# Causal masking and state recurrence of the SSD mixer, constant layout, and pacing of the background adaLN sums

A Trainium2 kernel in Tile, reviewed for correctness before it was run.

## The reference

~~~python
import jax, jax.numpy as jnp
from jax import lax
import numpy as np
D_MODEL = 1024
BATCH = 1
SEQ = 512
DEPTH = 1
CHUNK = 64
POOL_WINDOWS = (2, 4, 8, 16)
N_POOL_GROUPS = len(POOL_WINDOWS)
POOL_WIDTH = D_MODEL // 2
POOL_GROUP_DIM = POOL_WIDTH // N_POOL_GROUPS
SSM_HEAD_DIM = 64
SSM_WIDTH = 3 * D_MODEL // 2
SSM_HEADS = SSM_WIDTH // SSM_HEAD_DIM
SSM_GROUPS = 4
SSM_STATE = 128
CONV_WIDTH = 4
MIX_WIDTH = POOL_WIDTH + SSM_WIDTH
CONV_CHANNELS = SSM_WIDTH + 2 * SSM_GROUPS * SSM_STATE
IN_PROJ_WIDTH = POOL_WIDTH + SSM_WIDTH + CONV_CHANNELS + SSM_HEADS
D_FF = 2816
FFN_RES_WEIGHT = 0.5
N_SUBLAYERS = 3
NORM_EPS = 1e-5
kernel_name = "hybrid_pool_ssd_macaron_adaln_block"
def rmsnorm(x, g):
    xf = x.astype(jnp.float32)
    y = xf * lax.rsqrt(jnp.mean(xf * xf, axis=-1, keepdims=True) + NORM_EPS)
    return (y * g.astype(jnp.float32)).astype(x.dtype)
def modulate(h, shift, scale):
    return h * (1.0 + scale[:, None, :]) + shift[:, None, :]
def swiglu(h, w_in, w_out):
    a, b = jnp.split(h @ w_in, 2, axis=-1)
    return (jax.nn.silu(a) * b) @ w_out
def pool_mixer(u, w_pool, pool_scale):
    b, s, _ = u.shape
    ug = u.reshape(b, s, N_POOL_GROUPS, POOL_GROUP_DIM).astype(jnp.float32)
    cs = jnp.cumsum(ug, axis=1)
    t = jnp.arange(s)
    means = []
    for gi, w in enumerate(POOL_WINDOWS):
        csg = cs[:, :, gi]
        lo = jnp.pad(csg, ((0, 0), (w, 0), (0, 0)))[:, :s]
        cnt = jnp.minimum(t + 1, w).astype(jnp.float32)[None, :, None]
        means.append((csg - lo) / cnt)
    pooled = (jnp.stack(means, axis=2) - ug).astype(u.dtype)
    mixed = jnp.einsum('bsgc,gcd->bsgd', pooled, w_pool)
    return mixed.reshape(b, s, POOL_WIDTH) * pool_scale
def causal_depthwise_conv(u, w, bias):
    ch = u.shape[-1]
    y = lax.conv_general_dilated(u, w[:, None, :].astype(u.dtype), window_strides=(1,),
                                 padding=[(CONV_WIDTH - 1, 0)],
                                 dimension_numbers=('NWC', 'WIO', 'NWC'),
                                 feature_group_count=ch)
    return y + bias
def segsum(a):
    L = a.shape[-1]
    cs = jnp.cumsum(a, axis=-1)
    diff = cs[..., :, None] - cs[..., None, :]
    mask = jnp.tril(jnp.ones((L, L), dtype=bool))
    return jnp.where(mask, diff, -jnp.inf)
def ssd_chunked(xs, dt, A, Bm, Cm):
    b, s, h, p = xs.shape
    g, n = Bm.shape[2], Bm.shape[3]
    r = h // g
    c = s // CHUNK
    xd = (xs.astype(jnp.float32) * dt[..., None]).reshape(b, c, CHUNK, g, r, p)
    a = (dt * A).reshape(b, c, CHUNK, g, r)
    a = jnp.moveaxis(a, 2, -1)
    Bc = Bm.astype(jnp.float32).reshape(b, c, CHUNK, g, n)
    Cc = Cm.astype(jnp.float32).reshape(b, c, CHUNK, g, n)
    a_cs = jnp.cumsum(a, axis=-1)
    scores = jnp.einsum('bclgn,bcmgn->bcglm', Cc, Bc)
    M = scores[:, :, :, None] * jnp.exp(segsum(a))
    y_diag = jnp.einsum('bcgrlm,bcmgrp->bclgrp', M, xd)
    decay_states = jnp.moveaxis(jnp.exp(a_cs[..., -1:] - a_cs), -1, 2)
    states = jnp.einsum('bcmgn,bcmgrp->bcgrpn', Bc, xd * decay_states[..., None])
    chunk_decay = jnp.exp(a_cs[..., -1])
    def step(carry, inp):
        st, dec = inp
        return carry * dec[..., None, None] + st, carry
    init = jnp.zeros((b, g, r, p, n), jnp.float32)
    _, prev = lax.scan(step, init, (jnp.moveaxis(states, 1, 0), jnp.moveaxis(chunk_decay, 1, 0)))
    prev = jnp.moveaxis(prev, 0, 1)
    decay_out = jnp.moveaxis(jnp.exp(a_cs), -1, 2)
    y_off = jnp.einsum('bclgn,bcgrpn->bclgrp', Cc, prev) * decay_out[..., None]
    return (y_diag + y_off).reshape(b, s, h, p)
def hybrid_mixer(h, w_in, w_pool, pool_scale, conv_w, conv_b, dt_bias, a_log, d_skip, ssm_norm_g, w_out):
    b, s, _ = h.shape
    proj = h @ w_in
    i0 = POOL_WIDTH
    i1 = i0 + SSM_WIDTH
    i2 = i1 + CONV_CHANNELS
    u_pool, z, xbc, dt_raw = jnp.split(proj, [i0, i1, i2], axis=-1)
    y_pool = pool_mixer(u_pool, w_pool, pool_scale)
    xbc = jax.nn.silu(causal_depthwise_conv(xbc, conv_w, conv_b))
    xs, Bm, Cm = jnp.split(xbc, [SSM_WIDTH, SSM_WIDTH + SSM_GROUPS * SSM_STATE], axis=-1)
    xs = xs.reshape(b, s, SSM_HEADS, SSM_HEAD_DIM)
    Bm = Bm.reshape(b, s, SSM_GROUPS, SSM_STATE)
    Cm = Cm.reshape(b, s, SSM_GROUPS, SSM_STATE)
    dt = jax.nn.softplus(dt_raw.astype(jnp.float32) + dt_bias.astype(jnp.float32))
    A = -jnp.exp(a_log.astype(jnp.float32))
    y = ssd_chunked(xs, dt, A, Bm, Cm) + d_skip.astype(jnp.float32)[:, None] * xs.astype(jnp.float32)
    y = y.reshape(b, s, SSM_WIDTH) * jax.nn.silu(z.astype(jnp.float32))
    yg = y.reshape(b, s, SSM_GROUPS, SSM_WIDTH // SSM_GROUPS)
    yg = yg * lax.rsqrt(jnp.mean(yg * yg, axis=-1, keepdims=True) + NORM_EPS)
    y_ssm = (yg.reshape(b, s, SSM_WIDTH) * ssm_norm_g.astype(jnp.float32)).astype(h.dtype)
    return jnp.concatenate([y_pool, y_ssm], axis=-1) @ w_out
def setup_inputs(seed: int = 0) -> dict:
    key = jax.random.key(seed)
    ks = jax.random.split(key, 24)
    f32 = jnp.float32
    nrm = lambda k, shape, scale: jax.random.normal(k, shape, f32) * scale
    dt0 = jnp.exp(jax.random.uniform(ks[14], (DEPTH, SSM_HEADS), f32, np.log(1e-3), np.log(1e-1)))
    return {
        "x": nrm(ks[0], (BATCH, SEQ, D_MODEL), 1.0),
        "c": nrm(ks[1], (BATCH, D_MODEL), 1.0),
        "w_ada": nrm(ks[2], (DEPTH, D_MODEL, N_SUBLAYERS * 3 * D_MODEL), 0.5 * D_MODEL ** -0.5),
        "b_ada": nrm(ks[3], (DEPTH, N_SUBLAYERS * 3 * D_MODEL), 0.01),
        "norm_g": 1.0 + nrm(ks[4], (DEPTH, N_SUBLAYERS, D_MODEL), 0.02),
        "ffn1_in": nrm(ks[5], (DEPTH, D_MODEL, 2 * D_FF), D_MODEL ** -0.5),
        "ffn1_out": nrm(ks[6], (DEPTH, D_FF, D_MODEL), D_FF ** -0.5),
        "w_in": nrm(ks[7], (DEPTH, D_MODEL, IN_PROJ_WIDTH), D_MODEL ** -0.5),
        "w_pool": nrm(ks[8], (DEPTH, N_POOL_GROUPS, POOL_GROUP_DIM, POOL_GROUP_DIM), POOL_GROUP_DIM ** -0.5),
        "pool_scale": 1.0 + nrm(ks[9], (DEPTH, POOL_WIDTH), 0.02),
        "conv_w": nrm(ks[10], (DEPTH, CONV_WIDTH, CONV_CHANNELS), CONV_WIDTH ** -0.5),
        "conv_b": nrm(ks[11], (DEPTH, CONV_CHANNELS), 0.01),
        "dt_bias": dt0 + jnp.log(-jnp.expm1(-dt0)),
        "a_log": jnp.log(jax.random.uniform(ks[12], (DEPTH, SSM_HEADS), f32, 1.0, 16.0)),
        "d_skip": 1.0 + nrm(ks[13], (DEPTH, SSM_HEADS), 0.1),
        "ssm_norm_g": 1.0 + nrm(ks[15], (DEPTH, SSM_WIDTH), 0.02),
        "w_out": nrm(ks[16], (DEPTH, MIX_WIDTH, D_MODEL), MIX_WIDTH ** -0.5),
        "ffn2_in": nrm(ks[17], (DEPTH, D_MODEL, 2 * D_FF), D_MODEL ** -0.5),
        "ffn2_out": nrm(ks[18], (DEPTH, D_FF, D_MODEL), D_FF ** -0.5),
        "final_g": 1.0 + nrm(ks[19], (D_MODEL,), 0.02),
    }
def reference(x, c, w_ada, b_ada, norm_g, ffn1_in, ffn1_out, w_in, w_pool, pool_scale, conv_w, conv_b,
              dt_bias, a_log, d_skip, ssm_norm_g, w_out, ffn2_in, ffn2_out, final_g):
    bsz = c.shape[0]
    for layer in range(DEPTH):
        mod = (jax.nn.silu(c) @ w_ada[layer] + b_ada[layer]).reshape(bsz, N_SUBLAYERS, 3, D_MODEL)
        shift, scale, gate = mod[:, :, 0], mod[:, :, 1], mod[:, :, 2]
        h = modulate(rmsnorm(x, norm_g[layer, 0]), shift[:, 0], scale[:, 0])
        x = x + FFN_RES_WEIGHT * gate[:, 0, None, :] * swiglu(h, ffn1_in[layer], ffn1_out[layer])
        h = modulate(rmsnorm(x, norm_g[layer, 1]), shift[:, 1], scale[:, 1])
        mix = hybrid_mixer(h, w_in[layer], w_pool[layer], pool_scale[layer], conv_w[layer], conv_b[layer],
                           dt_bias[layer], a_log[layer], d_skip[layer], ssm_norm_g[layer], w_out[layer])
        x = x + gate[:, 1, None, :] * mix
        h = modulate(rmsnorm(x, norm_g[layer, 2]), shift[:, 2], scale[:, 2])
        x = x + FFN_RES_WEIGHT * gate[:, 2, None, :] * swiglu(h, ffn2_in[layer], ffn2_out[layer])
    return rmsnorm(x, final_g)
_first_inputs = setup_inputs
def setup_inputs(seed=0):
    import zlib
    import numpy as np
    out = dict(_first_inputs(seed))
    spreads = {}
    factors = {'b_ada': 4.56,
     'norm_g': 6.261,
     'pool_scale': 25.795,
     'conv_b': 64.0,
     'd_skip': 26.32,
     'ssm_norm_g': 64.0,
     'final_g': 8.214}
    for name, (base, spread) in spreads.items():
        noise = np.random.default_rng([zlib.crc32(name.encode()), seed]).standard_normal(out[name].shape)
        drawn = base * np.exp(spread * noise) if base else spread * noise
        out[name] = __import__('jax').numpy.asarray(drawn.astype(out[name].dtype))
    for name, factor in factors.items():
        out[name] = (out[name] * factor).astype(out[name].dtype)
    return out
_drawn_inputs = setup_inputs
def setup_inputs(seed=0):
    import zlib
    import numpy as np
    out = dict(_drawn_inputs(seed))
    spreads = {}
    factors = {'pool_scale': 56.937,
     'd_skip': 45.957,
     'ssm_norm_g': 66.26,
     'final_g': 22.959,
     'ffn2_in': 5.563,
     'ffn2_out': 5.541}
    for name, (base, spread) in spreads.items():
        noise = np.random.default_rng([zlib.crc32(name.encode()), seed]).standard_normal(out[name].shape)
        drawn = base * np.exp(spread * noise) if base else spread * noise
        out[name] = __import__('jax').numpy.asarray(drawn.astype(out[name].dtype))
    for name, factor in factors.items():
        out[name] = (out[name] * factor).astype(out[name].dtype)
    return out
~~~

## The kernel before

This version passed the check below.

Parts that the change does not touch are left out, as marked.

~~~python
from contextlib import ExitStack
import numpy as np
import concourse.bass as bass
import concourse.tile as tile
from concourse import mybir
F32 = mybir.dt.float32
F32R = mybir.dt.float32r
I32 = mybir.dt.int32
AF = mybir.ActivationFunctionType
ALU = mybir.AluOpType
PSUM = bass.MemoryType.PSUM
P = 128
NT = 512
HT = 256
KD = 8
NPAIR = 22
PORTIONS = ((0, 4), (4, 8), (8, 12), (12, 16), (16, 22))
FIRST = {1: 4, 2: 2}
QUADS = {1: 8, 2: 5}
NHEAD = 24
NG = 4
NCHK = 4
EPS = 1e-5
LATE1 = 2
LATE2 = 2
MLATE = 5
SPREAD1, SPREAD2, SPREAD3 = 3.6, 1.8, 2.4
RING = 5
RAW = 3
HELD = 2
AHEAD = 3
NROW = 2
LOADS = 8
NBIG = 48
NSQ = 2
NTMP = 8
WARM = 24
WARM1 = 7
WARM2 = 4
BOOST = 2
SUMS_IN = 1
TURN = 7
FILL_IN = 6
SPREAD_IN = 4
LAST_KS = (10, 11, 12, 3, 2, 1, 0, 13, 14, 15)
ORDER = 'd0 B0 C0 x0 x1 x2 B1 z4 C1 x3 z5 x4 x5 B2 z6 C2 x6 z7 x7 x8 z8 z9 B3 C3 x9 z10 x10 x11 z11 p3 p2 p1 p0'
STARTS = (6, 9, 12.0, 13.25, 16.75, 18, 22, 24, 27, 29, 31, 33)
HEAD = 0.0
STAGES = (0.75, 2, 3, 4)
SUMS, NORM = 4.75, 6
EVAC = 1
DT = (1.5, 1.5, 2, 4)
POOLS = (36, 34, 33, 33)
FULL = (0, NT)
HALF_A, HALF_B = (0, HT), (HT, NT)
C_BADA = 0
C_NG = C_BADA + 72
C_FG = C_NG + 24
C_CW = C_FG + 8
C_CB = C_CW + 80
C_PS = C_CB + 20
C_SG = C_PS + 4
C_DS = C_SG + 12
C_DTB = C_DS + 12
C_AL = C_DTB + NHEAD
C_ID = C_AL + NHEAD
NVEC = C_ID + P
K_TRI = 0
K_MASK = 128
K_CNT = 256
K_SEL = 282
NCONST = K_SEL + NHEAD
class Weights:
    def __init__(self, nc, pool, units, big):
        self.nc, self.pool, self.units, self.big = nc, pool, units, big
        self.raw, self.split = [], []
        self.first, self.ring = [0], [0]
        for _, count, _, kind in units:
            self.first.append(self.first[-1] + count)
            self.ring.append(self.ring[-1] + (kind is not True))
        self.at = self.done = 0
        self.unit = -1
        self.auto = False
        self.out = {False: 0, True: 0}
    def row(self):
        return self.pool.tile([P, 5, NT], F32, name="row", tag="row", bufs=NROW)
    def block(self):
        return self.pool.tile([P, KD * P], F32, name="w_raw", tag="w_raw", bufs=RAW)
    def load(self, upto):
        while len(self.raw) < min(upto, len(self.units)):
            ap, count, width, kind = self.units[len(self.raw)]
            if kind in (1, 2, 3) and kind is not True:
                self.raw.append(self.last)
                continue
            quad = kind == 0 and kind is not False
            if self.out[quad] == (NROW if quad else HELD):
                return
# ... lines 98 to 106 left out
    def part(self, raw, kind):
        V = self.nc.vector
        if kind == 0:
            return raw[:, 2::2]
        if kind == 1:
            V.tensor_tensor(out=raw[:, 1:4:2], in0=raw[:, 0:3:2], in1=raw[:, 3:4].broadcast_to([P, 2, NT]), op=ALU.add)
            V.tensor_tensor(out=raw[:, 2], in0=raw[:, 1], in1=raw[:, 2], op=ALU.add)
            return raw[:, 1:3]
        if kind == 2:
            return raw[:, 0:4:3]
        V.tensor_tensor(out=raw[:, 4], in0=raw[:, 2], in1=raw[:, 4], op=ALU.add)
        return raw[:, 4:5]
    def ensure(self, upto, between=None):
        nc = self.nc
        while len(self.split) < min(upto, len(self.units)):
            i = len(self.split)
            _, count, width, kind = self.units[i]
            self.load(i + 1)
            raw, self.raw[i] = self.raw[i], None
            if kind in (True, False) and type(kind) is bool:
                self.out[False] -= 1
            else:
                self.out[True] -= kind == 3
                raw = self.part(raw, kind)
            parts = []
            step = NT if kind is True else KD * P
            for c in range(0, count * width, step):
                n = min(step, count * width - c)
                if kind is True:
                    hi, lo = self.big(F32R), self.big(F32R)
                else:
                    hi = self.pool.tile([P, KD * P], F32R, name="w_hi", tag="w_hi", bufs=RING)
                    lo = self.pool.tile([P, KD * P], F32R, name="w_lo", tag="w_lo", bufs=RING)
                if type(kind) is bool:
                    r, h, l = raw[:, c:c + n], hi[:, :n], lo[:, :n]
                else:
                    r, h, l = raw, *(t[:, :n].rearrange("p (s n) -> p s n", n=NT) for t in (hi, lo))
                nc.scalar.copy(out=h, in_=r)
                if between:
                    between()
                nc.vector.tensor_tensor(out=l, in0=r, in1=h.bitcast(F32), op=ALU.subtract)
                parts += [(hi[:, j:j + width], lo[:, j:j + width]) for j in range(0, n, width)]
            self.split.append(parts)
    def fill(self, more=0):
        if not self.auto:
            return
        used = max(u for u in range(len(self.units) + 1) if self.first[u] <= self.done)
        want = min(self.unit + 1 + AHEAD + more, len(self.units))
        while len(self.split) < want and self.ring[len(self.split) + 1] - self.ring[used] <= RING:
            self.ensure(len(self.split) + 1)
        self.load(min(self.unit + AHEAD + LOADS + more, len(self.split) + LOADS))
    def next(self, hold=False):
        if self.first[self.unit + 1] == self.at:
            if not hold:
# ... lines 161 to 166 left out
        return part
    def take(self, n, hold=False):
        return [self.next(hold) for _ in range(n)]
    def release(self, n, fill=True):
# ... lines 171 to 173 left out
class Norm:
    def __init__(self, blk, sub):
        self.blk, self.sub, self.rs = blk, sub, {}
        self.h = [None] * KD
    def scale(self, k):
        pass
    def sums(self, sl):
# ... lines 181 to 188 left out
class Final(Norm):
    def scale(self, k):
        xs = self.blk.x[:, k, slice(*HALF_B)]
        self.blk.nc.scalar.activation(out=xs, in_=xs, func=AF.Copy, scale=self.blk.vec[:, C_FG + k:C_FG + k + 1])
    def finish(self):
# ... lines 194 to 212 left out
        V = nc.vector
# ... lines 214 to 232 left out
class Block:
    def __init__(self, ctx, tc, a):
        self.tc, self.nc, self.a = tc, tc.nc, a
        self.sb = ctx.enter_context(tc.tile_pool(name="sb", bufs=1))
        self.ps = ctx.enter_context(tc.tile_pool(name="ps", bufs=1, space=PSUM))
        self.W = Weights(self.nc, self.sb, self.plan(), self.big)
    def big(self, dt=F32):
        return self.sb.tile([P, NT], dt, name="big", tag="big", bufs=NBIG)
    def tmp(self, dt=F32):
        return self.sb.tile([P, NT], dt, name="tmp", tag="tmp", bufs=NTMP)
    def sq(self):
        return self.sb.tile([P, NT], F32, name="sq", tag="sq", bufs=NSQ)
    def bank(self, tag="mm"):
        return self.ps.tile([P, NT], F32, name="ps_" + tag, tag="all", bufs=8)
# ... lines 247 to 299 left out
    def mm3(self, ps, w, act, sl, first, last, again=False):
# ... lines 301 to 304 left out
        T = self.nc.tensor
# ... lines 306 to 313 left out
    def combine(self, h):
        V = self.nc.vector
# ... lines 316 to 340 left out
    def quad(self, h, g, outs):
        V, S, W = self.nc.vector, self.nc.scalar, self.W
# ... lines 343 to 354 left out
        block(x, ws[:n], low, True)
        S.copy(out=one[:, la], in_=x[:, la])
        block(y, ws[n:], [(act, HALF_A) for act in up], True)
        V.tensor_tensor(out=one[:, la], in0=one[:, la], in1=y, op=ALU.add)
        W.release(2 * n)
        ws = W.take(2 * n, hold=True)
        block(x, ws[n:], t2, False)
        S.copy(out=one[:, lb], in_=x[:, la])
        block(z, ws[:n], t1, True)
        S.copy(out=two[:, lb], in_=z)
        W.release(2 * n)
        outs = outs()
        outs[0]()
        wb = W.take(2 * n, hold=True)
        block(x, wb[n:], self.t3, False)
        V.tensor_tensor(out=two[:, lb], in0=two[:, lb], in1=x[:, la], op=ALU.add)
        outs[1]()
        W.fill()
        block(z, W.take(n, hold=True), [(act, HALF_B) for act in up], False)
        V.tensor_tensor(out=one[:, lb], in0=one[:, lb], in1=z, op=ALU.add)
        block(x, wb[:n], t4, False)
        W.release(3 * n)
        S.activation(out=one, in_=one, func=AF.Silu)
        for src, c in ((two, lb), (x, la)):
            V.scalar_tensor_tensor(out=two[:, c], in0=src[:, c], scalar=-1.0, in1=one[:, c], op0=ALU.mult, op1=ALU.mult)
        self.split(two, *g)
    def split(self, src, hi, lo, sl=FULL, pool=False):
        s = slice(*sl)
        n = sl[1] - sl[0]
        self.nc.scalar.copy(out=hi[:, s], in_=src[:, :n])
        eng = self.nc.gpsimd if pool else self.nc.vector
        eng.tensor_tensor(out=lo[:, s], in0=src[:, :n], in1=hi[:, s].bitcast(F32), op=ALU.subtract)
    def accumulate(self, acc, q):
        self.nc.gpsimd.tensor_tensor(out=acc, in0=acc, in1=q, op=ALU.add)
    def inv_root(self, v, y, t, u):
        V = self.nc.vector
# ... lines 391 to 405 left out
    def root_tiles(self, n):
        return [self.sb.tile([P, NCHK], F32, name="root", tag="root", bufs=8)[:, :n] for _ in range(4)]
    def roots(self, accs, sl, count):
# ... lines 409 to 412 left out
        v, y, t, u = self.root_tiles(n)
        self.nc.vector.tensor_scalar(out=v, in0=ps[:, 0:n], scalar1=1.0 / count, scalar2=EPS,
                                     op0=ALU.mult, op1=ALU.add)
        self.inv_root(v, y, t, u)
        return y
    def spread(self, y):
        n = y.shape[1]
        ps = self.bank()
        for j in range(n):
            self.nc.tensor.matmul(ps[:, j * P:(j + 1) * P], lhsT=y[:, j:j + 1].broadcast_to([P, P]), rhs=self.ident,
                                  start=True, stop=True)
        return ps[:, :n * P]
# ... lines 425 to 431 left out
        self.accumulate(acc[:, s], q)
    def ada_load(self, todo):
        row = self.W.row().rearrange("p s n -> p (s n)")
        ws = []
        for i, (j, k) in enumerate(todo):
            ws.append(row[:, i * KD * P:(i + 1) * KD * P])
            self.nc.sync.dma_start(out=ws[i], in_=self.a["ada"][j, k])
        return ws
    def ada_sum(self, j, k, w):
        sub, typ = divmod(j, 3)
        scale, bias, out = 1.0, self.bada[:, j, k:k + 1], self.mod[:, j, k:k + 1]
        if typ == 1:
            scale, bias, out = self.ng[:, sub, k:k + 1], self.gb[:, sub, k:k + 1], self.gs[:, sub, k:k + 1]
        elif typ == 2 and sub != 1:
            scale, bias = 0.5, self.hb[:, sub, k:k + 1]
        self.nc.vector.tensor_tensor_reduce(out=w, in0=w, in1=self.cb, scale=scale, scalar=bias,
                                            op0=ALU.mult, op1=ALU.add, accum_out=out)
    def ada_steps(self, js):
        steps = [(j, k) for j in js for k in range(KD)]
        ws = []
        for i, step in enumerate(steps):
            for j, k in steps[len(ws):i + 2]:
                ws.append(self.W.block())
                self.nc.sync.dma_start(out=ws[-1], in_=self.a["ada"][j, k])
            self.ada_sum(*step, ws[i])
            yield
    def background(self, h):
        both = self.combine(h)
        for i, _ in enumerate(self.ada_steps((2, 4, 3))):
            if i >= KD:
                yield
            elif i % 2:
                next(both)
                yield
    def pump(self, n):
        for _ in range(n):
            next(self.bg, None)
    def modulate(self, sub, k, sl, rs, h, pool):
        nc = self.nc
        n = sl[1] - sl[0]
# ... lines 472 to 475 left out
        if pool:
            nc.vector.tensor_tensor(out=t, in0=self.x[:, k, s], in1=rs, op=ALU.mult)
            h32 = self.tmp()[:, :n]
            nc.scalar.activation(out=h32, in_=t, func=AF.Identity, scale=gs, bias=shift)
            self.split(h32, hi, lo, sl, pool=True)
        else:
            nc.vector.scalar_tensor_tensor(out=t, in0=self.x[:, k, s], scalar=gs, in1=rs, op0=ALU.mult, op1=ALU.mult)
            nc.scalar.activation(out=hi[:, s], in_=t, func=AF.Identity, bias=shift)
            nc.vector.scalar_tensor_tensor(out=lo[:, s], in0=t, scalar=shift, in1=hi[:, s].bitcast(F32),
                                           op0=ALU.add, op1=ALU.subtract)
    def add_out(self, ps, m, sl, gate, stats):
        n = sl[1] - sl[0]
        xs = self.x[:, m, sl[0]:sl[1]]
        self.nc.vector.scalar_tensor_tensor(out=xs, in0=ps[:, :n], scalar=self.mod[:, gate, m:m + 1], in1=xs,
                                            op0=ALU.mult, op1=ALU.add)
        if stats == "last":
# ... lines 492 to 500 left out
    def out_halves(self, ms, acts, gate, norm, spread):
# ... lines 502 to 508 left out
        for sl in (HALF_A, HALF_B):
            prev = None
            for i, m in enumerate(ms):
# ... lines 512 to 515 left out
                if prev:
                    self.add_out(*prev, sl, gate, True)
                    if sl == HALF_B:
                        norm.scale(prev[1])
                prev = ps, m
                if sl == HALF_A:
                    self.W.fill(BOOST)
                    continue
                self.W.release(nk, False)
                if i == 0:
                    norm.sums(HALF_A)
# ... lines 527 to 532 left out
            if sl == HALF_B:
                norm.scale(prev[1])
    def in_halves(self, n, norm, finish):
        ws = []
        for sl in (HALF_A, HALF_B):
            pss = [self.bank() for _ in range(n)]
            for k in range(KD):
                if sl == HALF_A:
                    self.W.auto = False
                    ws += self.W.take(n, hold=True)
                    self.W.auto = True
# ... lines 544 to 556 left out
    def glu(self, pa, pb, sl, g):
# ... lines 558 to 561 left out
        g32 = self.tmp()[:, :n]
        nc.vector.tensor_tensor(out=g32, in0=sa, in1=pb[:, :n], op=ALU.mult)
        self.split(g32, g[0], g[1], sl)
    def pair(self, h, g):
# ... lines 566 to 604 left out
    def start(self):
        E = mybir.EngineType
        with self.tc.manual_schedule(engines={E.PE, E.Activation, E.DVE, E.Pool, E.SP}):
            return self.first_pairs()
    def first_pairs(self):
        nc, sb, a = self.nc, self.sb, self.a
        V, S = nc.vector, nc.scalar
        vec = sb.tile([P, NVEC], F32, name="vec")
        cst = sb.tile([P, NCONST], F32, name="cst")
        self.x = sb.tile([P, KD, NT], F32, name="x")
        for k in range(0, KD, 2):
            nc.sync.dma_start(out=self.x[:, k:k + 2, :], in_=a["x"][:, k:k + 2, :])
        self.cb = sb.tile([P, KD * P], F32, name="cb")
# ... lines 618 to 625 left out
        ones = sb.tile([P, P], F32, name="ones")
        V.memset(ones, 1.0)
        self.ones = ones
        self.mod = sb.tile([P, 9, KD], F32, name="mod")
        self.gs = sb.tile([P, 3, KD], F32, name="gs")
        self.sacc = sb.tile([P, NT], F32, name="sacc")
# ... lines 632 to 645 left out
        def row_tile():
            return self.W.pool.tile([P, KD * P], F32, name="w_hi", tag="w_hi", bufs=RING)
# ... lines 648 to 658 left out
        self.gb = sb.tile([P, 3, KD], F32, name="gb")
        self.hb = sb.tile([P, 3, KD], F32, name="hb")
# ... lines 661 to 695 left out
        T = nc.tensor
        for k in range(KD):
            load(k + 2)
            ws = self.W.take(2 * FIRST[1])
            if k == 0:
                for n, (a, b) in enumerate(((0, 0), (1, 0), (0, 1))):
                    for w, p in zip(ws, pss):
                        T.matmul(p, lhsT=w[a], rhs=h[0][b], start=n == 0, stop=False)
            else:
                for w, p in zip(ws, pss):
                    self.mm3(p, w, h[k], FULL, False, k == KD - 1)
            if k < KD - 1:
                rest = []
# ... lines 709 to 715 left out
        for j in range(FIRST[1]):
            self.glu(pss[2 * j], pss[2 * j + 1], FULL, gs[j])
        self.bg = self.background(h)
        nc.sync.dma_start(out=cst, in_=a["cst"])
        return h, gs
    def pool_mix(self, i, ps):
        nc, G = self.nc, self.nc.gpsimd
        win = 2 << i
        u, s = self.big(), self.tmp()
        nc.scalar.mul(out=s, in_=ps, mul=1.0 / win)
        nc.scalar.copy(out=u, in_=ps)
        step = 1
        while step < win:
            d = self.tmp()
            G.tensor_tensor(out=d[:, step:], in0=s[:, step:], in1=s[:, :NT - step], op=ALU.add)
            G.tensor_copy(out=d[:, :step], in_=s[:, :step])
            s, step = d, 2 * step
        e = win - 1
        G.tensor_tensor(out=s[:, :e], in0=s[:, :e], in1=self.cst[:, K_CNT + e - 1 - i:K_CNT + 2 * e - 1 - i], op=ALU.mult)
        G.tensor_tensor(out=u, in0=s, in1=u, op=ALU.subtract)
        return u
    def pool_out(self, i, d, act):
# ... lines 738 to 740 left out
        m = self.tmp()
        nc.scalar.activation(out=m, in_=ps, func=AF.Identity, scale=self.vec[:, C_PS + i:C_PS + i + 1])
        self.split(m, *act)
    def dt_all(self, ps):
        nc, V, S, T = self.nc, self.nc.vector, self.nc.scalar, self.nc.tensor
        sb = self.sb
        raw = self.tmp()
        S.copy(out=raw, in_=ps)
        yield
        pt = self.bank()
        NC = NCHK * NHEAD
        for c in range(NCHK):
            T.matmul(pt[:, c * NHEAD:(c + 1) * NHEAD], lhsT=raw[:, c * P:(c + 1) * P],
                     rhs=self.cst[:, K_SEL:K_SEL + NHEAD], start=True, stop=True)
        def col(name):
            return sb.tile([P, NCHK, NHEAD], F32, name=name)
        def flat(t):
            return t.rearrange("p c h -> p (c h)")
        def rep(ap):
            return ap.rearrange("p (o h) -> p o h", o=1).broadcast_to([P, NCHK, NHEAD])
        xb, r, s, s2, p = (col("dt%d" % i) for i in range(5))
        both = sb.tile([P, NCHK + 1, NHEAD], F32, name="both")
        e, ea = both[:, :NCHK], both[:, NCHK]
        V.tensor_copy(out=ea, in_=self.vec[:, C_AL:C_AL + NHEAD])
        V.tensor_tensor(out=xb, in0=pt[:, :NC].rearrange("p (c h) -> p c h", h=NHEAD),
                        in1=rep(self.vec[:, C_DTB:C_DTB + NHEAD]), op=ALU.add)
        V.scalar_tensor_tensor(out=e, in0=xb, scalar=-1.0, in1=xb, op0=ALU.mult, op1=ALU.min)
        S.activation(out=both, in_=both, func=AF.Exp)
        yield
# ... lines 770 to 782 left out
        for o in (0, 32):
            V.scalar_tensor_tensor(out=a2[:, :, o:o + NHEAD], in0=self.dt, scalar=-1.0, in1=rep(ea),
                                   op0=ALU.mult, op1=ALU.mult)
        yield
        pc = self.bank("t")
        T.matmul(pc[:, 0:NC], lhsT=self.tri, rhs=a2[:, :, 0:NHEAD], start=True, stop=True)
        pe = self.bank("t")
        T.matmul(pe[:, 0:NC], lhsT=self.ones, rhs=a2[:, :, 0:NHEAD], start=True, stop=True)
        pr = self.bank("t")
        for c in range(NCHK):
            T.matmul(pr[:, c * P:(c + 1) * P], lhsT=a2[:, c, :], rhs=self.tri, start=True, stop=True)
        self.ncs = col("ncs")
        S.mul(out=flat(self.ncs), in_=pc[:, 0:NC], mul=-1.0)
        self.dst = col("dst")
        V.tensor_tensor(out=flat(self.dst), in0=pe[:, 0:NC], in1=flat(self.ncs), op=ALU.add)
        S.activation(out=self.dst, in_=self.dst, func=AF.Exp)
        self.dec = col("dec")
        S.activation(out=flat(self.dec), in_=pe[:, 0:NC], func=AF.Exp)
        self.csr = sb.tile([P, NT], F32R, name="csr")
        S.copy(out=self.csr, in_=pr)
        V.tensor_tensor(out=self.csr[32:56, :], in0=pr[32:56, :], in1=self.csr[32:56, :].bitcast(F32),
                        op=ALU.subtract)
        self.sel = sb.tile([P, NHEAD], F32R, name="sel")
        S.copy(out=self.sel, in_=self.cst[:, K_SEL:K_SEL + NHEAD])
        self.maskr = sb.tile([P, P], F32R, name="maskr")
        S.copy(out=self.maskr, in_=self.cst[:, K_MASK:K_MASK + P])
        self.idr = sb.tile([P, P], F32R, name="idr")
        self.tc.keep_in_program_order(S.copy(out=self.idr, in_=self.ident))
    def conv(self, i, ps):
        V, S = self.nc.vector, self.nc.scalar
        acc = self.big()
        def tap(j):
            return self.cwh[:, 4 * i + j:4 * i + j + 1]
        S.activation(out=acc, in_=ps, func=AF.Identity, scale=tap(3), bias=self.cwh[:, 80 + i:81 + i])
        for s in range(1, 4):
            V.scalar_tensor_tensor(out=acc[:, s:], in0=ps[:, :NT - s], scalar=tap(3 - s), in1=acc[:, s:],
                                   op0=ALU.mult, op1=ALU.add)
        t = self.tmp()
        S.activation(out=t, in_=acc, func=AF.Tanh)
        V.scalar_tensor_tensor(out=acc, in0=t, scalar=1.0, in1=acc, op0=ALU.add, op1=ALU.mult)
        return acc
    def silu_z(self, i, ps, sl):
        n = sl[1] - sl[0]
        if i not in self.z:
            self.z[i] = self.big()
        t = self.tmp()[:, :n]
        self.nc.scalar.activation(out=t, in_=ps[:, :n], func=AF.Tanh, scale=0.5)
        self.nc.vector.scalar_tensor_tensor(out=self.z[i][:, slice(*sl)], in0=t, scalar=1.0, in1=ps[:, :n],
                                            op0=ALU.add, op1=ALU.mult)
    @staticmethod
    def c_(c):
        return slice(c * P, (c + 1) * P)
    @staticmethod
    def v4(t):
        return t.rearrange("p (c h d) -> p c h d", h=2, d=64)
    def head(self, g):
        S, T, c_ = self.nc.scalar, self.nc.tensor, self.c_
        bt, ct = self.convd.pop(12 + g), self.convd.pop(16 + g)
        pt = self.bank("t")
        for c in range(NCHK):
            T.transpose(out=pt[:, c_(c)], in_=bt[:, c_(c)], identity=self.ident)
        btok = self.big()
        S.copy(out=btok, in_=pt)
        pt = self.bank("t")
        for c in range(NCHK):
            T.matmul(pt[:, c_(c)], lhsT=bt[:, c_(c)], rhs=ct[:, c_(c)], start=True, stop=True)
        sc = self.big()
        S.copy(out=sc, in_=pt)
        self.grp[g] = {"btok": btok, "sc": sc, "ct": ct, "y": []}
    def one(self, p):
        V, S, T, G, c_, v4 = self.nc.vector, self.nc.scalar, self.nc.tensor, self.nc.gpsimd, self.c_, self.v4
        h0 = 2 * p
        sc = self.grp[p // 3]["sc"]
        xs = self.convd.pop(p)
        st = self.pair_st[p] = {"xs": xs, "e": []}
        pt = self.bank("t")
        for c in range(NCHK):
            T.transpose(out=pt[:, c_(c)], in_=xs[:, c_(c)], identity=self.ident)
        for hd in (h0, h0 + 1):
            pd = self.bank("t")
            T.matmul(pd, lhsT=self.idr, rhs=self.maskr.rearrange("p (o l) -> p o l", o=1).broadcast_to([P, NCHK, P]),
                     start=True, stop=False)
            T.matmul(pd, lhsT=self.sel[:, hd:hd + 1].broadcast_to([P, P]), rhs=self.csr, start=False, stop=True)
            e = self.big()
            for c in range(NCHK):
                S.activation(out=e[:, c_(c)], in_=pd[:, c_(c)], func=AF.Exp, bias=self.ncs[:, c, hd:hd + 1])
            st["e"].append(e)
        def heads(t, c0=0, c1=NCHK):
            return t[:, c0:c1, h0:h0 + 2].broadcast_to([P, c1 - c0, 2, 64])
        st["heads"] = heads
        xd = st["xd"] = self.big()
        V.tensor_tensor(out=v4(xd), in0=v4(pt), in1=heads(self.dt), op=ALU.mult)
        xe = st["xe"] = self.tmp()
        V.tensor_tensor(out=v4(xe[:, :3 * P]), in0=v4(xd[:, :3 * P]), in1=heads(self.dst, 0, 3), op=ALU.mult)
        for e in st["e"]:
            V.tensor_tensor(out=e, in0=e, in1=sc, op=ALU.mult)
        selp = st["selp"] = self.sb.tile([P, 2, 64], F32R, name="selp", tag="selp", bufs=2)
        G.tensor_copy(out=selp, in_=self.cst[:, K_SEL + h0:K_SEL + h0 + 2].broadcast_to([P, 2, 64]))
    def two(self, p):
        V, S, T, c_, v4 = self.nc.vector, self.nc.scalar, self.nc.tensor, self.c_, self.v4
        st = self.pair_st[p]
        heads, xd, xe, xs = st["heads"], st["xd"], st["xe"], st["xs"]
        btok = self.grp[p // 3]["btok"]
        pst = self.bank("t")
        for c in range(3):
            T.matmul(pst[:, c_(c)], lhsT=btok[:, c_(c)], rhs=xe[:, c_(c)], start=True, stop=True)
        pe = self.bank("t")
        T.matmul(pe[:, :3 * P], lhsT=st["selp"], rhs=self.csr[:, P:], start=True, stop=True)
        yd = self.bank("y")
        for c in range(NCHK):
            for r in range(2):
                T.matmul(yd[64 * r:64 * (r + 1), c_(c)], lhsT=xd[:, c * P + 64 * r:c * P + 64 * (r + 1)],
                         rhs=st["e"][r][:, c_(c)], start=True, stop=True)
        s = st["s"] = self.tmp()
        S.copy(out=s[:, c_(0)], in_=pst[:, c_(0)])
        ec = st["ec"] = self.tmp()
        S.activation(out=ec[:, :3 * P], in_=pe[:, :3 * P], func=AF.Exp)
        for c in (1, 2):
            V.tensor_tensor(out=v4(s[:, c_(c)]), in0=v4(s[:, c_(c - 1)]), in1=heads(self.dec, c, c + 1), op=ALU.mult)
            V.tensor_tensor(out=s[:, c_(c)], in0=s[:, c_(c)], in1=pst[:, c_(c)], op=ALU.add)
        V.scalar_tensor_tensor(out=xs, in0=xs, scalar=self.vec[:, C_DS + p:C_DS + p + 1], in1=yd,
                               op0=ALU.mult, op1=ALU.add)
    def three(self, p):
        V, S, T, G, c_ = self.nc.vector, self.nc.scalar, self.nc.tensor, self.nc.gpsimd, self.c_
        st, gr = self.pair_st.pop(p), self.grp[p // 3]
        y, ec = st["xs"], st["ec"]
        yo = self.bank("y")
        for c in range(3):
            T.matmul(yo[:, c_(c)], lhsT=st["s"][:, c_(c)], rhs=gr["ct"][:, c_(c + 1)], start=True, stop=True)
        V.tensor_tensor(out=ec[:, :3 * P], in0=ec[:, :3 * P], in1=yo[:, :3 * P], op=ALU.mult)
        self.accumulate(y[:, P:], ec[:, :3 * P])
        G.tensor_tensor(out=y, in0=y, in1=self.z.pop(p), op=ALU.mult)
        gr["y"].append(y)
    def squares(self, p):
        gr = self.grp[p // 3]
# ... lines 918 to 923 left out
    def group_norm(self, g):
        gr = self.grp.pop(g)
        rs = self.spread(gr["root"])
        for i, y in enumerate(gr["y"]):
            q = 3 * g + i
            self.nc.vector.scalar_tensor_tensor(out=y, in0=y, scalar=self.sgh[:, q:q + 1], in1=rs,
                                                op0=ALU.mult, op1=ALU.mult)
            self.acts[4 + q] = self.new_act()
            self.split(y, *self.acts[4 + q])
    def mixer(self, norm, after):
        V = self.nc.vector
        self.z, self.convd, self.grp, self.pair_st = {}, {}, {}, {}
        acts = self.acts = {}
        h = norm.h
        order = self.mixer_order()
        self.cwh = self.vec[:, C_CW:C_CW + 100]
        self.sgh = self.vec[:, C_SG:C_SG + 12]
        for t in (self.cwh, self.sgh):
            self.tc.keep_in_program_order(V.tensor_scalar(out=t, in0=t, scalar1=0.5, scalar2=None, op0=ALU.mult))
        def z_halves(pss, sl):
            for i, ps in enumerate(pss):
                self.silu_z(i, ps, sl)
        self.wdt = self.big()
        self.nc.sync.dma_start(out=self.wdt[:, :KD * 32], in_=self.a["w_dt"])
        self.in_halves(4, norm, z_halves)
        self.bg = self.ada_steps((5, 7, 6, 8))
        plan = []
        def at(time, f, *args):
            plan.append((time, f, args))
            plan.sort(key=lambda e: e[0])
        def until(time):
            while plan and plan[0][0] <= time:
                _, f, args = plan.pop(0)
                f(*args)
        for p, s in enumerate(STARTS):
            g = p // 3
            if p % 3 == 0:
                at(s + HEAD, self.head, g)
            for d, f in zip(STAGES, (self.one, self.two, self.three, self.squares)):
                at(s + d, f, p)
            if p % 3 == 2:
                at(s + SUMS, self.group_sums, g)
                at(s + NORM, self.group_norm, g)
        self.wpool = None
        def pool(i, ps):
            if self.wpool is None:
                self.wpool = self.big()
                self.nc.sync.dma_start(out=self.wpool, in_=self.a["w_pool"])
            d = self.pool_mix(i, ps)
            def later():
                acts[i] = self.new_act()
                self.pool_out(i, d, acts[i])
            at(POOLS[i], later)
        def conv(i, ps):
            self.convd[i] = self.conv(i, ps)
        for n, (kind, i) in enumerate(order):
            until(n)
            self.pump(1)
            if kind in ("dt", "in"):
                ps = self.bank()
                if kind == "dt":
                    for part in range(2):
                        for k in range(KD):
                            o = 32 * (k % 4)
                            self.nc.tensor.matmul(ps[o:o + 32, :], lhsT=self.wdt[:, k * 32:(k + 1) * 32],
                                                  rhs=h[k][part].bitcast(F32), start=part == 0 and k < 4,
                                                  stop=part == 1 and k >= 4)
                    dt = self.dt_all(ps)
                    for d in DT:
                        at(n + d, next, dt, None)
                    continue
                self.product(ps, None, h, mid=lambda f: until(n + f))
                if i < 4:
# ... lines 997 to 1001 left out
            else:
                ks = range(4, 10) if kind == "outA" else LAST_KS
                at(n + 1, self.out_full(i, [acts[k] for k in ks], 5, kind == "outB", lambda f: until(n + f)))
        until(len(order))
        assert not plan
        self.out_halves(range(MLATE, KD), [acts[k] for k in ks], 5, after(), SPREAD2)
    def run(self):
# ... lines 1009 to 1013 left out
        self.ffn(1, h, gs, 2, lambda: norm(1), LATE1, SPREAD1, (1, 1))
        self.mixer(norms[1], lambda: norm(2))
        gs = {j: self.new_act() for j in range(FIRST[2])}
        def glu_halves(pss, sl):
            for i in range(2):
                self.glu(pss[2 * i], pss[2 * i + 1], sl, gs[i])
        self.in_halves(4, norms[2], glu_halves)
        final = Final(self, 0)
        self.bg = self.combine(norms[2].h)
        self.ffn(2, norms[2].h, gs, 8, lambda: final, LATE2, SPREAD3, (2, 0))
        final.finish()
def constants():
    c = np.zeros((P, NCONST), np.float32)
    m, l = np.arange(P)[:, None], np.arange(P)[None, :]
    c[:, K_TRI:K_TRI + P] = m <= l
    c[:, K_MASK:K_MASK + P] = np.where(m <= l, 0.0, -1e30)
    at = K_CNT
    for win in (2, 4, 8, 16):
        c[:, at:at + win - 1] = win / np.arange(1, win, dtype=np.float32)
        at += win - 1
    for h in range(NHEAD):
        c[[h, 32 + h, 64 + h, 96 + h], K_SEL + h] = 1.0
    return c
def arrange(inputs):
    v = {n: np.asarray(a) for n, a in inputs.items()}
    a = {}
    a["x"] = v["x"][0].T.reshape(KD, P, NT).transpose(1, 0, 2)
    def cols(t):
        return t.reshape(-1, P).T
    a["c"] = np.tile(v["c"][0], (P, 1))
    vec = [cols(v["b_ada"][0]), cols(v["norm_g"][0].reshape(-1)), cols(v["final_g"]),
           v["conv_w"][0].reshape(4, 20, P).transpose(2, 1, 0).reshape(P, 80), cols(v["conv_b"][0]),
           cols(v["pool_scale"][0]), cols(v["ssm_norm_g"][0]), cols(np.repeat(v["d_skip"][0], 64)),
           np.tile(v["dt_bias"][0], (P, 1)), np.tile(v["a_log"][0], (P, 1)),
           np.eye(P, dtype=np.float32)]
    a["vec"] = np.concatenate(vec, axis=1)
    assert a["vec"].shape == (P, NVEC)
    a["cst"] = constants()
    a["ada"] = v["w_ada"][0].T.reshape(9, KD, P, KD * P)
    def w_in(t):
# ... lines 1054 to 1060 left out
    def w_quad(w, first):
        w = w.reshape(NPAIR, 2, P, 2, KD * P // 2)[first:]
        return np.stack([w[:, 1, :, 1], w[:, 0, :, 0], w[:, 1, :, 0], w[:, 0, :, 1]], axis=2).reshape(-1, P, 4 * NT)
    for f in (1, 2):
        if QUADS[f] < NPAIR:
# ... lines 1066 to 1073 left out
    a["ffn2_inH"] = a["ffn2_in"][0:4].reshape(4, P, 4, 2, P).transpose(2, 1, 3, 0, 4).reshape(4, P, KD * P)
    a["w_dt"] = np.zeros((P, KD, 32), np.float32)
    a["w_dt"][:, :, :NHEAD] = wi[:, 36 * P:].reshape(KD, P, NHEAD).transpose(1, 0, 2)
    a["w_dt"] = a["w_dt"].reshape(P, -1)
    a["w_pool"] = v["w_pool"][0].transpose(1, 0, 2).reshape(P, NT)
    return {n: np.ascontiguousarray(t) for n, t in a.items()}
def kernel(**inputs):
    import concourse.bacc as bacc
    from concourse.bass_utils import run_bass_kernel_spmd
    nc = bacc.Bacc("TRN2", target_bir_lowering=False, num_devices=1, dynamic_dma_scratch_size=1024)
    arrays, aps = {}, {}
    for name, t in arrange(inputs).items():
        arrays["in_%s_dram" % name] = t
        aps[name] = nc.dram_tensor("in_%s_dram" % name, t.shape, mybir.dt.from_np(t.dtype), kind="ExternalInput").ap()
    aps["out0"] = nc.dram_tensor("out_0_dram", (P, KD, HT), F32, kind="ExternalOutput").ap()
    aps["out1"] = nc.dram_tensor("out_1_dram", (HT, KD * P), F32, kind="ExternalOutput").ap()
# ... lines 1090 to 1092 left out
    first, second = (r.results[0]["out_%d_dram" % i] for i in range(2))
    return np.concatenate([first.transpose(1, 0, 2).reshape(KD * P, HT).T, second])[None]
~~~

## The change

The change takes the causal mask out of the per-head decay matmuls. GpSimd multiplies each group's score tile once by the 0/1 triangle, and each head clamps its decay factor to 1 while multiplying by those scores, so one 512-column matmul per head and two constant tiles go away. The two-step state recurrence becomes a fused multiply-add per head with a per-partition scalar. The adaLN reductions of the mixer phase are pinned in program order on the Vector engine and spread more thinly over the projections, with the rest done during the output products.

~~~diff
--- before.py
+++ after.py
@@ -65,11 +65,10 @@
 C_AL = C_DTB + NHEAD
 C_ID = C_AL + NHEAD
 NVEC = C_ID + P
 K_TRI = 0
-K_MASK = 128
-K_CNT = 256
-K_SEL = 282
+K_CNT = 128
+K_SEL = 154
 NCONST = K_SEL + NHEAD
 class Weights:
     def __init__(self, nc, pool, units, big):
         self.nc, self.pool, self.units, self.big = nc, pool, units, big
@@ -443,18 +442,20 @@
         if typ == 1:
             scale, bias, out = self.ng[:, sub, k:k + 1], self.gb[:, sub, k:k + 1], self.gs[:, sub, k:k + 1]
         elif typ == 2 and sub != 1:
             scale, bias = 0.5, self.hb[:, sub, k:k + 1]
-        self.nc.vector.tensor_tensor_reduce(out=w, in0=w, in1=self.cb, scale=scale, scalar=bias,
+        return self.nc.vector.tensor_tensor_reduce(out=w, in0=w, in1=self.cb, scale=scale, scalar=bias,
                                             op0=ALU.mult, op1=ALU.add, accum_out=out)
-    def ada_steps(self, js):
+    def ada_steps(self, js, pinned=False):
         steps = [(j, k) for j in js for k in range(KD)]
         ws = []
         for i, step in enumerate(steps):
             for j, k in steps[len(ws):i + 2]:
                 ws.append(self.W.block())
                 self.nc.sync.dma_start(out=ws[-1], in_=self.a["ada"][j, k])
-            self.ada_sum(*step, ws[i])
+            ins = self.ada_sum(*step, ws[i])
+            if pinned:
+                self.tc.keep_in_program_order(ins)
             yield
     def background(self, h):
         both = self.combine(h)
         for i, _ in enumerate(self.ada_steps((2, 4, 3))):
@@ -802,13 +803,9 @@
         S.copy(out=self.csr, in_=pr)
         V.tensor_tensor(out=self.csr[32:56, :], in0=pr[32:56, :], in1=self.csr[32:56, :].bitcast(F32),
                         op=ALU.subtract)
         self.sel = sb.tile([P, NHEAD], F32R, name="sel")
-        S.copy(out=self.sel, in_=self.cst[:, K_SEL:K_SEL + NHEAD])
-        self.maskr = sb.tile([P, P], F32R, name="maskr")
-        S.copy(out=self.maskr, in_=self.cst[:, K_MASK:K_MASK + P])
-        self.idr = sb.tile([P, P], F32R, name="idr")
-        self.tc.keep_in_program_order(S.copy(out=self.idr, in_=self.ident))
+        self.tc.keep_in_program_order(S.copy(out=self.sel, in_=self.cst[:, K_SEL:K_SEL + NHEAD]))
     def conv(self, i, ps):
         V, S = self.nc.vector, self.nc.scalar
         acc = self.big()
         def tap(j):
@@ -847,8 +844,11 @@
         for c in range(NCHK):
             T.matmul(pt[:, c_(c)], lhsT=bt[:, c_(c)], rhs=ct[:, c_(c)], start=True, stop=True)
         sc = self.big()
         S.copy(out=sc, in_=pt)
+        sc4 = sc.rearrange("p (c l) -> p c l", l=P)
+        self.nc.gpsimd.tensor_tensor(out=sc4, in0=sc4, in1=self.tri.rearrange("p (o l) -> p o l", o=1)
+                                     .broadcast_to([P, NCHK, P]), op=ALU.mult)
         self.grp[g] = {"btok": btok, "sc": sc, "ct": ct, "y": []}
     def one(self, p):
         V, S, T, G, c_, v4 = self.nc.vector, self.nc.scalar, self.nc.tensor, self.nc.gpsimd, self.c_, self.v4
         h0 = 2 * p
@@ -859,11 +859,9 @@
         for c in range(NCHK):
             T.transpose(out=pt[:, c_(c)], in_=xs[:, c_(c)], identity=self.ident)
         for hd in (h0, h0 + 1):
             pd = self.bank("t")
-            T.matmul(pd, lhsT=self.idr, rhs=self.maskr.rearrange("p (o l) -> p o l", o=1).broadcast_to([P, NCHK, P]),
-                     start=True, stop=False)
-            T.matmul(pd, lhsT=self.sel[:, hd:hd + 1].broadcast_to([P, P]), rhs=self.csr, start=False, stop=True)
+            T.matmul(pd, lhsT=self.sel[:, hd:hd + 1].broadcast_to([P, P]), rhs=self.csr, start=True, stop=True)
             e = self.big()
             for c in range(NCHK):
                 S.activation(out=e[:, c_(c)], in_=pd[:, c_(c)], func=AF.Exp, bias=self.ncs[:, c, hd:hd + 1])
             st["e"].append(e)
@@ -874,9 +872,9 @@
         V.tensor_tensor(out=v4(xd), in0=v4(pt), in1=heads(self.dt), op=ALU.mult)
         xe = st["xe"] = self.tmp()
         V.tensor_tensor(out=v4(xe[:, :3 * P]), in0=v4(xd[:, :3 * P]), in1=heads(self.dst, 0, 3), op=ALU.mult)
         for e in st["e"]:
-            V.tensor_tensor(out=e, in0=e, in1=sc, op=ALU.mult)
+            V.scalar_tensor_tensor(out=e, in0=e, scalar=1.0, in1=sc, op0=ALU.min, op1=ALU.mult)
         selp = st["selp"] = self.sb.tile([P, 2, 64], F32R, name="selp", tag="selp", bufs=2)
         G.tensor_copy(out=selp, in_=self.cst[:, K_SEL + h0:K_SEL + h0 + 2].broadcast_to([P, 2, 64]))
     def two(self, p):
         V, S, T, c_, v4 = self.nc.vector, self.nc.scalar, self.nc.tensor, self.c_, self.v4
@@ -897,10 +895,13 @@
         S.copy(out=s[:, c_(0)], in_=pst[:, c_(0)])
         ec = st["ec"] = self.tmp()
         S.activation(out=ec[:, :3 * P], in_=pe[:, :3 * P], func=AF.Exp)
         for c in (1, 2):
-            V.tensor_tensor(out=v4(s[:, c_(c)]), in0=v4(s[:, c_(c - 1)]), in1=heads(self.dec, c, c + 1), op=ALU.mult)
-            V.tensor_tensor(out=s[:, c_(c)], in0=s[:, c_(c)], in1=pst[:, c_(c)], op=ALU.add)
+            for r in range(2):
+                o = c * P + 64 * r
+                V.scalar_tensor_tensor(out=s[:, o:o + 64], in0=s[:, o - P:o - P + 64],
+                                       scalar=self.dec[:, c, 2 * p + r:2 * p + r + 1], in1=pst[:, o:o + 64],
+                                       op0=ALU.mult, op1=ALU.add)
         V.scalar_tensor_tensor(out=xs, in0=xs, scalar=self.vec[:, C_DS + p:C_DS + p + 1], in1=yd,
                                op0=ALU.mult, op1=ALU.add)
     def three(self, p):
         V, S, T, G, c_ = self.nc.vector, self.nc.scalar, self.nc.tensor, self.nc.gpsimd, self.c_
@@ -945,9 +946,9 @@
                 self.silu_z(i, ps, sl)
         self.wdt = self.big()
         self.nc.sync.dma_start(out=self.wdt[:, :KD * 32], in_=self.a["w_dt"])
         self.in_halves(4, norm, z_halves)
-        self.bg = self.ada_steps((5, 7, 6, 8))
+        self.bg = self.ada_steps((5, 7, 6, 8), True)
         plan = []
         def at(time, f, *args):
             plan.append((time, f, args))
             plan.sort(key=lambda e: e[0])
@@ -977,9 +978,9 @@
         def conv(i, ps):
             self.convd[i] = self.conv(i, ps)
         for n, (kind, i) in enumerate(order):
             until(n)
-            self.pump(1)
+            self.pump({"outA": 1, "outB": 2}.get(kind, 1 - n % 2))
             if kind in ("dt", "in"):
                 ps = self.bank()
                 if kind == "dt":
                     for part in range(2):
@@ -1025,9 +1026,8 @@
 def constants():
     c = np.zeros((P, NCONST), np.float32)
     m, l = np.arange(P)[:, None], np.arange(P)[None, :]
     c[:, K_TRI:K_TRI + P] = m <= l
-    c[:, K_MASK:K_MASK + P] = np.where(m <= l, 0.0, -1e30)
     at = K_CNT
     for win in (2, 4, 8, 16):
         c[:, at:at + win - 1] = win / np.arange(1, win, dtype=np.float32)
         at += win - 1
~~~

## The check

The check is the build for the chip, then a run in the instruction-level simulator with its race detector on. The run must end, and the outputs must be finite and agree with the reference within bounds. The ways it can end:

A. it passes
B. a data race: two accesses to the same memory (SBUF, PSUM or DRAM) that nothing orders, a PSUM bank conflict among them
C. a semaphore race: a wait that different increments can meet, or an increment or clear that is not ordered with a wait and can change what the wait sees
D. deadlock or hang: instructions wait on each other for ever, whether the build finds the cycle, the simulator stops, or the run times out
E. NaN or inf turns up in an output or on the way
F. wrong values: finite, but they differ from the reference by more than the check allows
G. a read of memory that was never written or still holds another tile's data, or an access out of bounds
H. the build refuses the kernel: no space, an operand or instruction that the hardware rules do not allow, or a check of the builder such as low-precision accumulation
I. the chip stops the program with an error

## The review, before the run

**Decay factors in `one` (highest risk).** Before, `pd` held the cumulative sum plus -1e30 below the diagonal, so every exponent was at most about 0. Now `pd` holds only cs_l, and `S.activation(..., func=AF.Exp, bias=self.ncs[:, c, hd:hd + 1])` computes exp(cs_l - cs_m) for every (m, l) of a 128×128 block. For m > l the exponent is the positive sum of -a over the tokens between them.

Size of that exponent:
- `norm_g` is scaled by 6.261 and 1 + scale is about 1 ± 0.3, so h has rms about 6.5 and `dt_raw` has a spread of about 6.5.
- `dt_bias` lies between about -6.9 and -2.3, so the mean of softplus is roughly 0.9. Single tokens reach 10 or more.
- |A| lies between 1 and 16. Across 128 tokens the sum is about 115 at |A| = 1 and about 1800 at |A| = 16.
- fp32 exp overflows at 88.7, so nearly every head writes +inf into `e`, at many places of the lower-left corner of each block.

The next instruction is `scalar_tensor_tensor(in0=e, scalar=1.0, in1=sc, op0=ALU.min, op1=ALU.mult)`. It gives min(inf, 1) = 1, then 1·0 = 0, so no NaN forms and the final output would be right. The inf is nevertheless stored in an SBUF tile by the Exp. A simulator that requires finite instruction results stops there. The clamp sits after the exponential; it would have to sit before it. The old code never produced a non-finite value here, and the visible part of the softplus takes exp of min(-x, x).

**Mask on the scores.** `sc` is bt.T @ ct, so partition is m and column is l; `K_TRI` is m <= l. The orientation is right. The GpSimd operands are in SBUF, and `S.copy` evacuates PSUM first. Tile orders copy, in-place multiply and later DVE reads. `self.tri` is used by the last `dt_all` step at time 4, and the first `head` is at 6. Safe.

**Matmul into `pd`.** It is now one matmul with `start=True, stop=True` over a whole bank, with both operands F32R as before. Safe.

**Lower triangle.** The true factor is at most 1, so the clamp only removes rounding excess. Safe.

**State recurrence.** `o = c*P + 64*r` and `self.dec[:, c, 2*p + r:...]` match the old `heads(self.dec, c, c + 1)` layout. `dec` comes from the ones-matmul, so it is equal on all partitions and valid as a [P, 1] scalar. Input and output ranges of `s` are disjoint, and only `pst` is in PSUM. Safe.

**Constants.** 1 + 3 + 7 + 15 = 26, so `K_CNT` = 128 and `K_SEL` = 154 agree with the loop in `constants`. The visible code has no use of `K_MASK`, `maskr` or `idr` left.

**Pump counts.** `ada_steps` has 4·8 = 32 steps. The 33 projections give 17 pumps (even n). `out_halves` handles m 5–7 with only the last ks, so outA must cover eight blocks and outB five: 8 + 10 more, 35 in all. Gate 5 is complete by n = 14, before any output add.

**`w_raw` slots.** RAW = 3, with at most HELD = 2 weights. Step i allocates block i+1 and then sums block i at once. The fourth allocation needs no more than that sum, which does not depend on it. Pinning the sums on DVE closes no cycle here. The exact rule of `keep_in_program_order` is not visible, so a small deadlock chance stays.

**Races.** No manual semaphores are added. The changed DVE and the fewer PE instructions remain under Tile's tracking. SBUF use shrinks.

**Least trust:** the unmasked Exp in `one`. Whether the run tolerates a transient inf decides between a pass and a stop.

A 0.37, B 0.01, C 0.01, D 0.04, E 0.50, F 0.03, G 0.01, H 0.03, I 0.00

Forecast: E.

## The result

The version produced NaN or inf.

~~~text
NonfiniteError: dt.float32@ps_t_4361_set:[[512, 128], [1, 128]]_acted has 4578 nonfinite elements, 27.94189453125%
~~~

## The repair

A later version passed the same check. Against the failing version:

~~~diff
--- before.py
+++ after.py
@@ -1,16 +1,17 @@
 from contextlib import ExitStack
 import numpy as np
 import concourse.bass as bass
 import concourse.tile as tile
 from concourse import mybir
 F32 = mybir.dt.float32
 F32R = mybir.dt.float32r
+BF16 = mybir.dt.bfloat16
 I32 = mybir.dt.int32
 AF = mybir.ActivationFunctionType
 ALU = mybir.AluOpType
 PSUM = bass.MemoryType.PSUM
 P = 128
 NT = 512
 HT = 256
 KD = 8
 NPAIR = 22
@@ -60,20 +61,21 @@
 C_CB = C_CW + 80
 C_PS = C_CB + 20
 C_SG = C_PS + 4
 C_DS = C_SG + 12
 C_DTB = C_DS + 12
 C_AL = C_DTB + NHEAD
 C_ID = C_AL + NHEAD
 NVEC = C_ID + P
 K_TRI = 0
-K_CNT = 128
-K_SEL = 154
+K_MASK = 128
+K_CNT = 256
+K_SEL = 282
 NCONST = K_SEL + NHEAD
 class Weights:
     def __init__(self, nc, pool, units, big):
         self.nc, self.pool, self.units, self.big = nc, pool, units, big
         self.raw, self.split = [], []
         self.first, self.ring = [0], [0]
         for _, count, _, kind in units:
             self.first.append(self.first[-1] + count)
             self.ring.append(self.ring[-1] + (kind is not True))
@@ -798,19 +800,23 @@
         V.tensor_tensor(out=flat(self.dst), in0=pe[:, 0:NC], in1=flat(self.ncs), op=ALU.add)
         S.activation(out=self.dst, in_=self.dst, func=AF.Exp)
         self.dec = col("dec")
         S.activation(out=flat(self.dec), in_=pe[:, 0:NC], func=AF.Exp)
         self.csr = sb.tile([P, NT], F32R, name="csr")
         S.copy(out=self.csr, in_=pr)
         V.tensor_tensor(out=self.csr[32:56, :], in0=pr[32:56, :], in1=self.csr[32:56, :].bitcast(F32),
                         op=ALU.subtract)
         self.sel = sb.tile([P, NHEAD], F32R, name="sel")
-        self.tc.keep_in_program_order(S.copy(out=self.sel, in_=self.cst[:, K_SEL:K_SEL + NHEAD]))
+        S.copy(out=self.sel, in_=self.cst[:, K_SEL:K_SEL + NHEAD])
+        self.maskr = sb.tile([P, P], BF16, name="maskr")
+        S.copy(out=self.maskr, in_=self.cst[:, K_MASK:K_MASK + P])
+        self.idr = sb.tile([P, P], BF16, name="idr")
+        self.tc.keep_in_program_order(S.copy(out=self.idr, in_=self.ident))
     def conv(self, i, ps):
         V, S = self.nc.vector, self.nc.scalar
         acc = self.big()
         def tap(j):
             return self.cwh[:, 4 * i + j:4 * i + j + 1]
         S.activation(out=acc, in_=ps, func=AF.Identity, scale=tap(3), bias=self.cwh[:, 80 + i:81 + i])
         for s in range(1, 4):
             V.scalar_tensor_tensor(out=acc[:, s:], in0=ps[:, :NT - s], scalar=tap(3 - s), in1=acc[:, s:],
                                    op0=ALU.mult, op1=ALU.add)
@@ -839,47 +845,46 @@
         for c in range(NCHK):
             T.transpose(out=pt[:, c_(c)], in_=bt[:, c_(c)], identity=self.ident)
         btok = self.big()
         S.copy(out=btok, in_=pt)
         pt = self.bank("t")
         for c in range(NCHK):
             T.matmul(pt[:, c_(c)], lhsT=bt[:, c_(c)], rhs=ct[:, c_(c)], start=True, stop=True)
         sc = self.big()
         S.copy(out=sc, in_=pt)
-        sc4 = sc.rearrange("p (c l) -> p c l", l=P)
-        self.nc.gpsimd.tensor_tensor(out=sc4, in0=sc4, in1=self.tri.rearrange("p (o l) -> p o l", o=1)
-                                     .broadcast_to([P, NCHK, P]), op=ALU.mult)
         self.grp[g] = {"btok": btok, "sc": sc, "ct": ct, "y": []}
     def one(self, p):
         V, S, T, G, c_, v4 = self.nc.vector, self.nc.scalar, self.nc.tensor, self.nc.gpsimd, self.c_, self.v4
         h0 = 2 * p
         sc = self.grp[p // 3]["sc"]
         xs = self.convd.pop(p)
         st = self.pair_st[p] = {"xs": xs, "e": []}
         pt = self.bank("t")
         for c in range(NCHK):
             T.transpose(out=pt[:, c_(c)], in_=xs[:, c_(c)], identity=self.ident)
         for hd in (h0, h0 + 1):
             pd = self.bank("t")
-            T.matmul(pd, lhsT=self.sel[:, hd:hd + 1].broadcast_to([P, P]), rhs=self.csr, start=True, stop=True)
+            T.matmul(pd, lhsT=self.idr, rhs=self.maskr.rearrange("p (o l) -> p o l", o=1).broadcast_to([P, NCHK, P]),
+                     start=True, stop=False)
+            T.matmul(pd, lhsT=self.sel[:, hd:hd + 1].broadcast_to([P, P]), rhs=self.csr, start=False, stop=True)
             e = self.big()
             for c in range(NCHK):
                 S.activation(out=e[:, c_(c)], in_=pd[:, c_(c)], func=AF.Exp, bias=self.ncs[:, c, hd:hd + 1])
             st["e"].append(e)
         def heads(t, c0=0, c1=NCHK):
             return t[:, c0:c1, h0:h0 + 2].broadcast_to([P, c1 - c0, 2, 64])
         st["heads"] = heads
         xd = st["xd"] = self.big()
         V.tensor_tensor(out=v4(xd), in0=v4(pt), in1=heads(self.dt), op=ALU.mult)
         xe = st["xe"] = self.tmp()
         V.tensor_tensor(out=v4(xe[:, :3 * P]), in0=v4(xd[:, :3 * P]), in1=heads(self.dst, 0, 3), op=ALU.mult)
         for e in st["e"]:
-            V.scalar_tensor_tensor(out=e, in0=e, scalar=1.0, in1=sc, op0=ALU.min, op1=ALU.mult)
+            V.tensor_tensor(out=e, in0=e, in1=sc, op=ALU.mult)
         selp = st["selp"] = self.sb.tile([P, 2, 64], F32R, name="selp", tag="selp", bufs=2)
         G.tensor_copy(out=selp, in_=self.cst[:, K_SEL + h0:K_SEL + h0 + 2].broadcast_to([P, 2, 64]))
     def two(self, p):
         V, S, T, c_, v4 = self.nc.vector, self.nc.scalar, self.nc.tensor, self.c_, self.v4
         st = self.pair_st[p]
         heads, xd, xe, xs = st["heads"], st["xd"], st["xe"], st["xs"]
         btok = self.grp[p // 3]["btok"]
         pst = self.bank("t")
         for c in range(3):
@@ -1021,18 +1026,19 @@
         self.in_halves(4, norms[2], glu_halves)
         final = Final(self, 0)
         self.bg = self.combine(norms[2].h)
         self.ffn(2, norms[2].h, gs, 8, lambda: final, LATE2, SPREAD3, (2, 0))
         final.finish()
 def constants():
     c = np.zeros((P, NCONST), np.float32)
     m, l = np.arange(P)[:, None], np.arange(P)[None, :]
     c[:, K_TRI:K_TRI + P] = m <= l
+    c[:, K_MASK:K_MASK + P] = np.where(m <= l, 0.0, -1e30)
     at = K_CNT
     for win in (2, 4, 8, 16):
         c[:, at:at + win - 1] = win / np.arange(1, win, dtype=np.float32)
         at += win - 1
     for h in range(NHEAD):
         c[[h, 32 + h, 64 + h, 96 + h], K_SEL + h] = 1.0
     return c
 def arrange(inputs):
     v = {n: np.asarray(a) for n, a in inputs.items()}
~~~

## Which parts matter

Each of these was run through the same check:

- only the part of the repair at lines 8 to 8 (from `I32 = mybir.dt.int32`) of the failing version: produced NaN or inf, as before
- only the part of the repair at lines 69 to 70 (from `K_CNT = 128`) of the failing version: produced NaN or inf, as before
- only the part of the repair at lines 848 to 850 (from `sc4 = sc.rearrange("p (c l) -> p c l", l=P)`) of the failing version: produced NaN or inf, as before
- the repair without its part at lines 848 to 850 (from `sc4 = sc.rearrange("p (c l) -> p c l", l=P)`) of the failing version: passed the check
- the repair without its part at lines 863 to 863 (from `T.matmul(pd, lhsT=self.sel[:, hd:hd + 1].broadcast_to([P, P]), rhs=sel`) of the failing version: produced NaN or inf, as before
- the repair without its part at lines 876 to 1030 (from `V.scalar_tensor_tensor(out=e, in0=e, scalar=1.0, in1=sc, op0=ALU.min, `) of the failing version: produced NaN or inf, as before

## Why

**Fault.** The change removes the masking matmul in `one` (`lhsT=self.idr`, `rhs=self.maskr...`). What remains is `T.matmul(pd, lhsT=self.sel[:, hd:hd + 1].broadcast_to([P, P]), rhs=self.csr, start=True, stop=True)`.

`pd` then holds the cumulative sum cs_l on every partition. The next line, `S.activation(out=e[:, c_(c)], in_=pd[:, c_(c)], func=AF.Exp, bias=self.ncs[:, c, hd:hd + 1])`, adds -cs_m on partition m and computes exp(cs_l - cs_m).

`a` is negative, so cs falls along a chunk. For m <= l the exponent is at most about 0. For m > l it is the positive sum of dt·|A| over the tokens between. fp32 exp overflows above about 88.7, so far from the diagonal the result is inf.

**The message.** The pattern `[[512, 128], [1, 128]]` on a `ps_t` tile is 128 partitions by 128 columns of a 512-column bank, which is `pd[:, c_(c)]`. `_acted` fits a ScalarE activation result. The other Exps that read a "t" bank cover 96 or 384 columns. A `S.copy` in `two` has the same shape, but nothing feeding its bank was newly made non-finite before that point.

The numbers agree. 4578 / 16384 is 27.94 %. The strict half m > l has 128·127/2 = 8128 places, so about 56 % of it overflowed. If every token contributed equally, that would be all pairs more than about 32 tokens apart, at roughly 2.8 per token.

**Why the new guards come too late.** `scalar_tensor_tensor(out=e, in0=e, scalar=1.0, in1=sc, op0=ALU.min, op1=ALU.mult)` clamps `e` only after the Exp has written it. The triangle multiply on `sc` touches a different tile. Neither changes the exponent, and the check stops at the Exp.

**What the repair does.** It restores three things that work together:
- `K_MASK` and its row in `constants`, with -1e30 where m > l;
- the tiles `maskr` and `idr`;
- the first accumulating matmul into `pd`.

The exponent above 0 becomes about -1e30 and Exp gives 0. This is a cure: the overflow no longer happens.

The runs agree. The repair without the matmul at line 863 still fails. The repair without lines 876 to 1030 still fails: the mask columns then stay zero, because `constants` never fills them, so the restored matmul adds nothing. Restoring only the `K_CNT`/`K_SEL` lines fails, because nothing uses the mask.

**What has nothing to do with it.**
- Removing the `sc4` triangle multiply: alone it fails, and the repair passes without it.
- The `BF16` import alone fails. The dtype is not the cure either, since the first kernel passed with F32R mask tiles.
- The pinned `ada_steps`, the new pump counts and the fused state recurrence stay in the passing version.

**Not settled.** The run over lines 876 to 1030 joins the clamp's removal with the mask constant, so keeping the clamp beside a working mask is not run; by the code it should be harmless. The message does not name the head or the chunk. Whether the failing version's output would have been right if the inf were tolerated is not run.

## On a chip

Probably not through these values: if Exp gives inf or a very large number, `ALU.min` with 1.0 should give 1 and the zeroed `sc` then gives 0, so the output would stay right. This rests on reading the code; the result of Exp for large finite inputs on the chip, and of the Vector engine's min on inf, is not shown. The check objects to the intermediate inf itself.

## The review in hindsight

The review was right in cause and letter. The deciding step was to compute the exponent at the places the old mask had covered: "For m > l the exponent is the positive sum of -a over the tokens between them", with sums of 115 to 1800 against the limit of 88.7. It then separated a correct final value from an inf stored on the way: "The clamp sits after the exponential; it would have to sit before it."

One slip is real but harmless. The paragraph headed "Lower triangle" speaks of the kept places, where the true factor is at most 1. In the layout the review gives itself, partition m and column l, the kept half m <= l is the upper one.

The review left 0.37 on a pass and named one open question: whether the run tolerates a transient inf. The list under The check already bears on it, since ending E covers NaN or inf "in an output or on the way". The run showed that a transient inf is not tolerated.

## What to carry to other kernels

When a mask moves from before an exponential to after it, work out the exponent at the masked places with the real input scales. In fp32 the Exp of a sum above about 88.7 is already inf, and this check stops at the instruction that writes it, even if a later min and a multiply by zero would remove it. A clamp meant to prevent overflow must act on the argument of Exp, not on its result. When a constant-driven mask is put back, check that the constant is filled as well as read: here the repair with the restored matmul still failed when its part with the mask constant (and the clamp's removal) was left out, so that the mask columns stayed zero.
